# A change to a kernel

A Trainium2 kernel in raw Bass. Each change is traced through the code before it is run; then its result is given, and at the end why.

## The inputs

From the reference program:

~~~python
D_MODEL = 1024
BATCH = 1
SEQ = 128
DEPTH = 2
DEC_BATCH = 1
DEC_SEQ = 128
PAST_LEN = 128
GRID_W = 64
D_CONV = 512
N_HEADS = 8
HEAD_DIM = 64
V_DIM = 2 * HEAD_DIM
ATTN_W = N_HEADS * V_DIM
AXIS_DIM = HEAD_DIM // 2
ROPE_BASE = 10000.0
Q_BLOCK = 128
D_FF = 2816
N_EXPERTS = 8
TOP_K = 2
D_FF_EXPERT = 1408
N_DENSE = (DEPTH + 1) // 2
N_MOE = DEPTH // 2
ALPHA = (2 * DEPTH) ** 0.25
BETA = (8 * DEPTH) ** -0.25
LN_EPS = 1e-5
D_IN = 3 * D_CONV + 3 * ATTN_W + 2 * D_MODEL
IN_SPLITS = [D_CONV, 2 * D_CONV, 3 * D_CONV, 3 * D_CONV + ATTN_W, 3 * D_CONV + 2 * ATTN_W,
             3 * D_CONV + 3 * ATTN_W, 3 * D_CONV + 3 * ATTN_W + D_MODEL]
kernel_name = 'hybrid_diffusion_conv_diffattn_step'
_drawn_inputs = setup_inputs
def setup_inputs(seed: int = 0) -> dict:
    key = jax.random.key(seed)
    ks = iter(jax.random.split(key, 40))
    def nrm(shape, scale):
        return jax.random.normal(next(ks), shape, jnp.float32) * scale
    d = D_MODEL
    return {
        'x_prompt': nrm((BATCH, SEQ, d), 1.0),
        'x_sample': nrm((DEC_BATCH, DEC_SEQ, d), 1.0),
        'cache_k': nrm((DEC_BATCH, DEPTH, N_HEADS, PAST_LEN, V_DIM), 1.0),
        'cache_v': nrm((DEC_BATCH, DEPTH, N_HEADS, PAST_LEN, V_DIM), 1.0),
        'c': nrm((DEC_BATCH, d), 1.0),
        'c_ctx': nrm((d,), 1.0),
        'ln_in_g': 1.0 + nrm((d,), 0.02),
        'ln_in_b': nrm((d,), 0.02),
        'ada_w': nrm((DEPTH, d, 6 * d), 0.5 * d ** -0.5),
        'ada_b': nrm((DEPTH, 6 * d), 0.02),
        'w_in': nrm((DEPTH, d, D_IN), d ** -0.5),
        'conv_w': nrm((DEPTH, 3, D_CONV), 0.5),
        'conv_b': nrm((DEPTH, D_CONV), 0.02),
        'w_conv_out': nrm((DEPTH, D_CONV, d), D_CONV ** -0.5),
        'lam_q1': nrm((DEPTH, HEAD_DIM), 0.1),
        'lam_k1': nrm((DEPTH, HEAD_DIM), 0.1),
        'lam_q2': nrm((DEPTH, HEAD_DIM), 0.1),
        'lam_k2': nrm((DEPTH, HEAD_DIM), 0.1),
        'subln_g': 1.0 + nrm((DEPTH, V_DIM), 0.02),
        'w_attn_out': nrm((DEPTH, ATTN_W, d), ATTN_W ** -0.5),
        'w_out': nrm((DEPTH, d, d), BETA * d ** -0.5),
        'ln1_g': 1.0 + nrm((DEPTH, d), 0.02),
        'ln1_b': nrm((DEPTH, d), 0.02),
        'ln2_g': 1.0 + nrm((DEPTH, d), 0.02),
        'ln2_b': nrm((DEPTH, d), 0.02),
        'ffn_w_gate': nrm((N_DENSE, d, D_FF), d ** -0.5),
        'ffn_w_up': nrm((N_DENSE, d, D_FF), d ** -0.5),
        'ffn_w_down': nrm((N_DENSE, D_FF, d), BETA * D_FF ** -0.5),
        'moe_router': nrm((N_MOE, d, N_EXPERTS), d ** -0.5),
        'moe_w_gate': nrm((N_MOE, N_EXPERTS, d, D_FF_EXPERT), d ** -0.5),
        'moe_w_up': nrm((N_MOE, N_EXPERTS, d, D_FF_EXPERT), d ** -0.5),
        'moe_w_down': nrm((N_MOE, N_EXPERTS, D_FF_EXPERT, d), BETA * D_FF_EXPERT ** -0.5),
    }
def setup_inputs(seed=0):
    import zlib
    import numpy as np
    out = dict(_drawn_inputs(seed))
    spreads = {}
    factors = {'ln_in_b': 2.677,
     'conv_b': 31.312,
     'lam_q1': 7.013,
     'lam_k1': 8.0,
     'lam_q2': 6.765,
     'lam_k2': 8.0,
     'subln_g': 39.687,
     'ln_in_g': 2.774}
    for name, (base, spread) in spreads.items():
        noise = np.random.default_rng([zlib.crc32(name.encode()), seed]).standard_normal(out[name].shape)
        drawn = base * np.exp(spread * noise) if base else spread * noise
        out[name] = __import__('jax').numpy.asarray(drawn.astype(out[name].dtype))
    for name, factor in factors.items():
        out[name] = (out[name] * factor).astype(out[name].dtype)
    return out
~~~

## The kernel

This version passes the check below. Parts that the changes do not touch are left out, as marked.

~~~python
import math
from contextlib import ExitStack
import concourse.bass as bass
from concourse import mybir
F32 = mybir.dt.float32
F32R = mybir.dt.float32r
ALU = mybir.AluOpType
ACT = mybir.ActivationFunctionType
AX_X = mybir.AxisListType.X
P = 128
D = 1024
KD = D // P
T = 128
G = 2
DEPTH = 2
# ... lines 16 to 24 left out
COL = 512
D_IN = 6656
IN_BLOCKS = D_IN // COL
ADA_BLOCKS = 6 * D // COL
QUAD = 4
# ... lines 30 to 34 left out
LATE = 22
OUT_QUAD = 3
WIDE = (COL, COL, FF - 2 * COL)
ALPHA = (2 * DEPTH) ** 0.25
# ... lines 39 to 46 left out
JOBS = HEADS * G
IDLE = 8
PASSES = NE + 3
B_GB, B_GC, B_U, B_Q, B_K, B_V, B_GCONV, B_GATTN = 0, 1, 2, 3, 5, 7, 9, 11
# ... lines 51 to 54 left out
def program(nc, a, out):
    with ExitStack() as ctx:
# ... lines 57 to 72 left out
        ident = sb("ident", [P, P])
# ... lines 74 to 84 left out
        mv = sb("mv", [P, G, 2])
        sd = sb("sd", [P, G + 1])
        rstd = sb("rstd", [P, G])
# ... lines 88 to 96 left out
        end_st = sb("end_st", [P, 2])
# ... lines 98 to 104 left out
        before = sb("before", [P, P])
# ... lines 106 to 116 left out
        bank = [ctx.enter_context(nc.psum_tensor(f"bank{i}", [P, COL], F32)) for i in range(8)]
# ... lines 118 to 123 left out
        gate_bc = [[flat[:, b * 1024:(b + 1) * 1024] for b in bs] for bs in ((B_K, B_K + 1), (B_U, B_GATTN + 1))]
# ... lines 125 to 131 left out
        best_y = [flat[:, b * 1024:(b + 2) * 1024].rearrange("p (g d) -> p g d", g=G) for b in (B_Q, B_V)]
# ... lines 133 to 138 left out
        ln_gb = [flat[:, b * 1024:(b + 2) * 1024].rearrange("p (w d) -> p w d", w=2) for b in (B_GCONV, 0, 0, 0, 0)]
# ... lines 140 to 176 left out
        ld_c, ld_cache, ld_ln = sem("ld_c"), sem("ld_cache"), sem("ld_ln")
        stored, kv_kept = sem("stored"), sem("kv_kept")
        ident_ok, const_ok = sem("ident_ok"), sem("const_ok")
        pool_s, dve_s, act_s = sem("pool_s"), sem("dve_s"), sem("act_s")
# ... lines 181 to 183 left out
        stats_ok, std_ok, nmr_ok, xhat_ok, x_ok = (sem(n) for n in ("stats_ok", "std_ok", "nmr_ok", "xhat_ok", "x_ok"))
# ... lines 185 to 209 left out
        back_sel, back_t, back_ok, rows_summed, back_mm = (
            sem(n) for n in ("back_sel", "back_t", "back_ok", "rows_summed", "back_mm"))
        slot_mm, slot_ok = sem("slot_mm"), sem("slot_ok")
        end_x, end_mean = sem("end_x"), sem("end_mean")
        scaled_ok, rstd_ok, diag_ok, fin_mm, fin_ok = (sem(n) for n in ("scaled_ok", "rstd_ok", "diag_ok", "fin_mm", "fin_ok"))
# ... lines 215 to 273 left out
        late_halves = range(2 * LATE, 2 * DEPTH * ADA_BLOCKS)
# ... lines 275 to 327 left out
        def _(sp):
            def free(i):
                if i >= 2 * SLOTS:
                    kind, n, half = stream[i - 2 * SLOTS]
                    if kind == "ada":
                        sp.wait_ge(ada_sum, 2 * n + half + 1)
                    elif kind == "weights":
                        sp.wait_ge(lo_done, split_count(n, half))
            def fill(r, half, src, k, n):
                dst = raw[:, r, 2 * half * UNIT:2 * half * UNIT + k * n].rearrange("p (k n) -> p k n", n=n)
                sp.dma_start(dst, src).then_inc(raw_in[r][half], 16)
# ... lines 339 to 366 left out
            def expert(q, w, others, others_at=SLOTS):
                for j in range(PER_EXPERT):
                    if j == others_at:
                        others()
                    for half in range(2):
                        s = j % SLOTS
                        sp.wait_ge(lo_done, (q + (j // SLOTS - 1)) * (PARTS * SLOTS) + (PARTS * s + 2 * half + 2))
                        fill(s, half, *pass_part(j, half, *w))
            def x_load(p):
                sp.dma_start(x_slot, x_rows[bass.ds(p * P, P), :]).then_inc(x_in, 16)
            def y_store(p, done):
                sp.wait_ge(y_ok, p * 2 + 2)
                sp.dma_start(y_rows[bass.ds(p * P, P), :], y_slot).then_inc(done, 16)
            def fill_first(n):
                for half in range(2):
# ... lines 382 to 385 left out
                    sp.dma_start(tile.rearrange("p (k n) -> p k n", k=KD),
                                 a["ada_w"][0][:, c0:c0 + COL // 2].rearrange("(k p) n -> p k n", p=P)).then_inc(landed, 16)
            def fill_unit(pos, unit):
# ... lines 389 to 394 left out
                sp.dma_start(raw[:, r, c0:c0 + UNIT].rearrange("p (k n) -> p k n", n=COL), src.rearrange("(k p) n -> p k n", p=P))\
                    .then_inc(raw_in[r][part] if unit % 2 else unit_in[pos][unit // 2], 16)
            for g, name in enumerate(("x_prompt", "x_sample")):
                sp.dma_start(x[:, g, :], a[name][0]).then_inc(ld_x[g], 16)
# ... lines 399 to 402 left out
            for i, (kind, n, half) in enumerate(stream):
                if i < N_FIRST:
                    continue
                free(i)
                r, part, _ = seat(i)
                if kind == "none":
                    sp.sem_inc(raw_in[r][part], 16)
                    continue
# ... lines 411 to 415 left out
            def first_rows():
                sp.wait_ge(x_sent, 16 * 2 * G)
                sp.wait_ge(gx_t, 1)
                x_load(1)
            def one(p, e):
                def between():
                    y_store(p - 1, y_sent)
                    sp.wait_ge(gx_t, p + 1)
                    x_load(p + 1)
                expert(p * Q_EXPERT + q, of(e), between)
            expert(q, of(0), first_rows, 2 * SLOTS)
            sp.wait_ge(plan_ok, 1)
            last_pass = sp.value_load(plan[0:1, 0:1], min_val=NE - 1, max_val=PASSES - 1)
            with sp.Fori(1, last_pass) as p:
                one(p, sp.value_load(plan[0:1, bass.ds(p, 1)], min_val=0, max_val=NE - 1))
# ... lines 431 to 439 stand in the diff
        def _(pool):
            n_self = [0]
            def then(ins):
                n_self[0] += 1
                ins.then_inc(pool_s, 1)
                pool.wait_ge(pool_s, n_self[0])
            def vec(row, src, n):
                pool.dma_start(vec_rows[row:row + n, :], src.rearrange("(n p) -> n p", p=P)).then_inc(ld_vec, 16)
            then(pool.memset(ident[:, :], 0.0))
            then(pool.affine_select(out=ident[:, :], in_=ident[:, :], compare_op=ALU.not_equal, fill=1.0, base=0,
                                    pattern=[[-1, P]], channel_multiplier=1))
            pool.sem_inc(ident_ok, 1)
            then(pool.memset(eps_c[:, :], EPS))
            pool.sem_inc(const_ok, 1)
            pool.wait_ge(rows_clear, 1)
            for l in range(DEPTH):
# ... lines 456 to 469 left out
            then(pool.affine_select(out=before[:, :], in_=all_ones[:, :], compare_op=ALU.is_gt, fill=0.0, base=0,
                                    pattern=[[1, P]], channel_multiplier=-1))
            then(pool.memset(pad[:, :, :], 0.0))
            pool.sem_inc(const_ok, 1)
            def load_ln(n):
                g, b = [(a["ln_in_g"], a["ln_in_b"]), (a["ln1_g"][0], a["ln1_b"][0]), (a["ln2_g"][0], a["ln2_b"][0]),
                        (a["ln1_g"][1], a["ln1_b"][1]), (a["ln2_g"][1], a["ln2_b"][1])][n]
                pool.dma_start(ln_gb[n][:, 0, :], g.unsqueeze(0).to_broadcast([P, D])).then_inc(ld_ln, 16)
                pool.dma_start(ln_gb[n][:, 1, :], b.unsqueeze(0).to_broadcast([P, D])).then_inc(ld_ln, 16)
# ... lines 479 to 483 left out
            def make_x(n):
                pool.wait_ge(ld_ln, 32 * (n + 1))
                for g in range(G):
                    pool.wait_ge(xhat_ok, 2 * (G * n + g + 1))
                    then(pool.tensor_tensor(x[:, g, :], xhat_at[n][:, g, :], ln_gb[n][:, 0, :], ALU.mult))
                    then(pool.tensor_tensor(x[:, g, :], x[:, g, :], ln_gb[n][:, 1, :], ALU.add))
                pool.sem_inc(x_ok, 1)
            for l in range(DEPTH):
                if l:
                    pool.wait_ge(j_sq, JOBS * l)
                for i, name in enumerate(("lam_q1", "lam_k1", "lam_q2", "lam_k2")):
# ... lines 495 to 511 left out
                for n in range(2 * l, 2 * l + gates):
                    if n % 2:
                        pool.wait_ge(merged, 2 * l + 2)
                    for g in range(G):
                        pool.dma_start(gate_bc[n % 2][g], gate_rows[n, g:g + 1, :].to_broadcast([P, D])).then_inc(gate_in[n % 2], 16)
# ... lines 517 to 534 left out
            pool.wait_ge(m_t, 4 * DEPTH)
# ... lines 536 to 543 left out
            pool.wait_ge(gate_row, DEPTH + 1)
            pool.dma_start(gate_rows[3].rearrange("g (k d) -> k g d", d=P),
                           ada_rows[0:KD, 0, G * P:2 * G * P].rearrange("k (g d) -> k g d", d=P)).then_inc(gate_kept, 16)
            pool.wait_ge(gate_kept, 16 * (DEPTH + 1))
            for g in range(G):
                pool.dma_start(gate_bc[1][g], gate_rows[3, g:g + 1, :].to_broadcast([P, D])).then_inc(gate_in[1], 16)
            pool.wait_ge(ld_ln, 32 * 2 * DEPTH)
# ... lines 551 to 555 left out
            pool.sem_inc(x_ok, 1)
# ... lines 557 to 564 left out
        def _(act):
            act_n = [0]
            def then(ins):
                act_n[0] += 1
                ins.then_inc(act_s, 1)
                act.wait_ge(act_s, act_n[0])
            def hi(q, s, units=range(PARTS), kind=FULL):
                for unit in units:
                    at, n = cut(kind, unit)
# ... lines 574 to 578 left out
                    nc.scalar.activation(w_hi[:, unit, 0:n], raw[:, r, at:at + n], ACT.Copy).then_inc(hi_done, 1)
            def ln_std(n, g):
                act.wait_ge(stats_ok, G * n + g + 1)
                nc.scalar.activation(sd[:, g:g + 1], mv[:, g, 1:2], ACT.Sqrt, bias=eps_c[:, 0:1]).then_inc(std_ok, 1)
            def ln_scale(n, g):
# ... lines 584 to 586 left out
                for half in range(2):
                    at = slice(half * COL, (half + 1) * COL)
# ... lines 589 to 596 left out
            def modulated_hi(n, g, half):
# ... lines 598 to 600 left out
                at = slice(4 * half, 4 * half + 4)
                nc.scalar.activation(xT_hi[:, at, g, :], modulated[:, g, at, :], ACT.Copy).then_inc(mod_hi, 1)
# ... lines 603 to 624 left out
            def ada_copy(i):
# ... lines 626 to 628 left out
                nc.scalar.activation(ada_rows[:, ROWS_AT[i], :], bank[ADA][:, :], ACT.Copy).then_inc(ada_out, 1)
            def gates_in_rows(l):
                act.wait_ge(gate_t, l + 1)
                at = slice(0, (2 - l) * G * P)
                nc.scalar.activation(ada_rows[0:KD, 0, at], bank[0][0:KD, at], ACT.Copy).then_inc(gate_row, 1)
# ... lines 634 to 656 left out
            def gathered(p):
                for i in range(2):
                    act.wait_ge(gx_t, p + 1)
                    nc.scalar.activation(xT_hi[:, 4 * i:4 * i + 4, 0, :], four(bank[i]), ACT.Copy).then_inc(gx_hi, 1)
            def one_pass(q, p, last, first=False):
                for j in range(PER_EXPERT):
                    nq, ns, n = q + (j + 1) // SLOTS, (j + 1) % SLOTS, (PASS_KINDS + [FULL])[j + 1]
                    ahead = j < PER_EXPERT - 1 or not last
                    if j in (5, 6, 7):
# ... lines 666 to 668 left out
                        nc.scalar.activation(hT_hi[:, k0:k1, 0, :], bank[4 + c % 2][:, 0:(k1 - k0) * T].rearrange("p (k t) -> p k t", t=T),
                                             ACT.Copy).then_inc(hT_hi_ok, 1)
                    if ahead:
                        hi(nq, ns, (0, 1), n)
                    if j == 4 and first:
                        act.wait_ge(gate_t, DEPTH + 1)
                        nc.scalar.activation(ada_rows[0:KD, 0, G * P:2 * G * P], bank[5][0:KD, 0:G * P], ACT.Copy).then_inc(gate_row, 1)
# ... lines 676 to 681 left out
                    if j == 8:
# ... lines 683 to 687 left out
                        nc.scalar.activation(y_slot[:, 0:COL], bank[6][:, :], ACT.Copy).then_inc(y_ok, 1)
# ... lines 689 to 695 left out
                    if j == 8:
                        multiplied(act, q + j // SLOTS, j % SLOTS)
                        nc.scalar.activation(y_slot[:, COL:2 * COL], bank[7][:, :], ACT.Copy).then_inc(y_ok, 1)
                    if j == 4 and last:
                        act.sem_inc(rows_go, 1)
# ... lines 701 to 707 left out
            act.dma_start(bias_rows[0:DEPTH * 6 * KD, :], a["ada_b"].rearrange("l (n p) -> (l n) p", p=P)).then_inc(ld_first, 16)
# ... lines 709 to 719 left out
            at = G * (QUAD - 1)
            nc.scalar.activation(cond_st[:, :, at:at + G], cond[:, :, :].rearrange("p g k -> p k g"), ACT.Copy).then_inc(silu_ok, 1)
            def first_unit_hi(n):
# ... lines 723 to 730 left out
                nc.scalar.activation(w_hi[:, n % PARTS, :], raw[:, r, c0:c0 + UNIT], ACT.Copy).then_inc(hi_done, 1)
            def first_modulated(i):
# ... lines 733 to 739 left out
                for g, done in enumerate((first_act, first_dve)):
                    act.wait_ge(done, i + 1)
                    nc.scalar.activation(xT_hi[:, ks, g, :], modulated[:, g, ks, :], ACT.Copy).then_inc(first_hi, 1)
# ... lines 743 to 749 left out
            for l in range(DEPTH):
                q0 = turn0[l]
                def evacuated(pos, as_is=False):
# ... lines 753 to 757 left out
                    if b < B_GCONV:
                        if b == B_GB:
                            act.wait_ge(x_ok, 2 * l + 1)
                        nc.scalar.activation(blk(b, 0), banks[0][:, :], ACT.Copy).then_inc(in_out0, 1)
                    elif as_is:
                        for g, kept in enumerate((in_out0, in_out1)):
                            nc.scalar.activation(blk(b, g), banks[g][:, :], ACT.Copy).then_inc(kept, 1)
# ... lines 765 to 767 left out
                def conv_part(c):
                    act.wait_ge(conv_f, KC * l + c + 1)
                    nc.scalar.activation(hT_hi[:, c, :, :], conv_res(c), ACT.Copy).then_inc(conv_hi, 1)
                def qk_kept(j):
# ... lines 772 to 775 left out
                    nc.scalar.activation(qkT[:, j % 2, 0:n], bank[QK][:, 0:n], ACT.Copy).then_inc(j_qkT, 1)
# ... lines 777 to 791 left out
                def heads_std(half):
                    act.wait_ge(j_sq, JOBS * l + JOBS // 2 * (half + 1))
                    at = slice(JOBS // 2 * half, JOBS // 2 * (half + 1))
                    nc.scalar.activation(osd[:, at], osq[:, at], ACT.Sqrt, bias=eps_c[:, 0:1], scale=1.0 / VD).then_inc(osd_ok, 1)
                def heads_turned(some):
                    for i in some:
                        act.wait_ge(oT_t, 4 * l + i + 1)
                        k0 = 4 - 4 * (i // 2)
                        nc.scalar.activation(hT_hi[:, k0:k0 + 4, i % 2, :], four(bank[i % 2]), ACT.Copy,
                                             scale=sublng[:, l:l + 1]).then_inc(oT_hi, 1)
# ... lines 802 to 806 left out
                for tick in ticks(l):
# ... lines 808 to 824 left out
                    if tick == STEP0[l] + 2 * JOBS and l == 0:
                        for g, kept in enumerate((in_out0, in_out1)):
# ... lines 827 to 847 left out
                else:
                    act.wait_ge(slot_mm, 1)
                    nc.scalar.activation(slot_no, bank[2][:, P:2 * P], ACT.Copy).then_inc(slot_ok, 1)
# ... lines 851 to 853 left out
                if l == 0:
                    for e in range(DENSE_PARTS):
                        expert(q0 + e * Q_EXPERT, e, e + 1 == DENSE_PARTS)
                    nc.scalar.activation(sd[:, G:G + 1], eps_c[:, 0:1], ACT.Sqrt)
                    to_next(2, turn0[1])
                else:
                    for i, b in enumerate((6, 7, 4, 5)):
                        act.wait_ge(xt_t, i + 1)
                        nc.scalar.activation(tokens[:, i // 2, i % 2 * COL:(i % 2 + 1) * COL], bank[b][:, :], ACT.Copy)\
# ... lines 863 to 867 left out
                    act.sem_inc(y_sent, 16)
                    for i, picked in enumerate((sel_half, gx_t)):
                        act.wait_ge(picked, 1)
                        nc.scalar.activation(xT_hi[:, 4 * i:4 * i + 4, 0, :], four(bank[i]), ACT.Copy).then_inc(gx_hi, 1)
# ... lines 872 to 877 left out
                    nc.scalar.activation(sd[:, G:G + 1], eps_c[:, 0:1], ACT.Sqrt)
                    act.wait_ge(end_x, 1)
                    nc.scalar.activation(best_y[1][:, 0, :], x[:, 0, :], ACT.Copy, scale=-1.0 / D,
                                         accum_out=end_st[:, 0:1]).then_inc(end_mean, 1)
                    act.wait_ge(end_mean, 1)
# ... lines 883 to 895 stand in the diff
            V = nc.vector
            def then(ins):
                dve_n[0] += 1
                ins.then_inc(dve_s, 1)
                dve.wait_ge(dve_s, dve_n[0])
            def lo(q, s, units=range(PARTS), kind=FULL):
                for unit in units:
                    at, n = cut(kind, unit)
                    r, half, _ = ring(q, s, unit // 2)
                    dve.wait_ge(hi_done, q * (PARTS * SLOTS) + (PARTS * s + unit + 1))
                    at += half * 2 * UNIT
                    V.tensor_tensor(w_lo[:, unit, 0:n], raw[:, r, at:at + n], w_hi[:, unit, 0:n].bitcast(F32),
                                    ALU.subtract).then_inc(lo_done, 1)
            def statistics(g):
                for half in range(2):
                    ins = V.bn_stats(st[:, g, half, :], x[:, g, half * COL:(half + 1) * COL])
                then(ins)
                V.bn_aggr(mv[:, g, :], st[:, g, :, :].rearrange("p a b -> p (a b)")).then_inc(stats_ok, 1)
            def scales(n, g):
                dve.wait_ge(std_ok, G * n + g + 1)
                then(V.reciprocal(rstd[:, g:g + 1], sd[:, g:g + 1]))
                V.scalar_tensor_tensor(out=nmr[:, g:g + 1], in0=mv[:, g, 0:1], scalar=-1.0, in1=rstd[:, g:g + 1],
# ... lines 918 to 924 left out
            def modulated_rests(n, g, half):
                dve.wait_ge(mod_hi, 2 * (G * (n - 1) + g) + half + 1)
                at = slice(4 * half, 4 * half + 4)
                V.tensor_tensor(xT_lo[:, at, g, :], modulated[:, g, at, :], xT_hi[:, at, g, :].bitcast(F32), ALU.subtract)\
                    .then_inc(mod_ok, 1)
            def residual_norm(n, q):
                dve.wait_ge(gate_in[n % 2], 16 * G * (n // 2 + 1))
                dve.wait_ge(x_ok, n + 1)
                def gated(g, half):
                    bc = gate_bc[n % 2][g][:, half * COL:(half + 1) * COL]
                    then(V.tensor_tensor(bc, bank[4 + 2 * g + half][:, :], bc, ALU.mult))
                def added(g, half):
                    at = slice(half * COL, (half + 1) * COL)
                    then(V.scalar_tensor_tensor(out=x[:, g, at], in0=x[:, g, at], scalar=ALPHA, in1=gate_bc[n % 2][g][:, at],
                                                op0=ALU.mult, op1=ALU.add))
                def half_statistics(g, half):
                    then(V.bn_stats(st[:, g, half, :], x[:, g, half * COL:(half + 1) * COL]))
                    if half:
                        V.bn_aggr(mv[:, g, :], st[:, g, :, :].rearrange("p a b -> p (a b)")).then_inc(stats_ok, 1)
                for half in range(2):
                    dve.wait_ge(group_out, 2 * n + half + 1)
                    gated(0, half)
                    added(0, half)
                    half_statistics(0, half)
                scales(n + 1, 0)
                if n < 2 * DEPTH - 2:
# ... lines 951 to 1006 left out
            def route():
# ... lines 1008 to 1023 left out
                dve.sem_inc(mask_ok, 1)
                then(V.tensor_tensor(rs[:, 2, :], rs[:, 1, :], rs[:, 0, :], ALU.subtract))
                dve.sem_inc(r_max, 1)
# ... lines 1027 to 1062 left out
            def passes():
# ... lines 1064 to 1066 left out
                for i in range(PASSES - NE):
                    then(V.scalar_tensor_tensor(out=chosen, in0=rank, scalar=float(i), in1=wide[:, 0, NE:2 * NE], op0=ALU.is_equal, op1=ALU.mult))
                    then(V.tensor_tensor_reduce(out=junk, in0=chosen, in1=iota[:, :], scale=1.0, scalar=float(NE), op0=ALU.mult,
                                                op1=ALU.add, accum_out=plan_f[:, NE + i:NE + i + 1]))
                then(V.tensor_copy(plan[:, :], plan_f[:, :]))
                dve.sem_inc(plan_ok, 1)
# ... lines 1073 to 1078 left out
            def gathered(p, halves=range(2)):
                for i in halves:
                    dve.wait_ge(gx_hi, p * 2 + (i + 1))
                    V.tensor_tensor(xT_lo[:, 4 * i:4 * i + 4, 0, :], four(bank[i]),
                                    xT_hi[:, 4 * i:4 * i + 4, 0, :].bitcast(F32), ALU.subtract).then_inc(gx_ok, 1)
# ... lines 1084 to 1091 left out
            def one_pass(q, p, last, between={}):
                for j in range(PER_EXPERT):
                    nq, ns, n = q + (j + 1) // SLOTS, (j + 1) % SLOTS, (PASS_KINDS + [FULL])[j + 1]
                    ahead = j < PER_EXPERT - 1 or not last
                    if j in (5, 6, 7):
# ... lines 1097 to 1099 left out
                        V.tensor_tensor(hT_lo[:, k0:k1, 0, :], bank[4 + c % 2][:, 0:(k1 - k0) * T].rearrange("p (k t) -> p k t", t=T),
                                        hT_hi[:, k0:k1, 0, :].bitcast(F32), ALU.subtract).then_inc(hT_ok, 1)
# ... lines 1102 to 1117 left out
            def expert_residual_norm(n):
                dve.wait_ge(gate_in[n % 2], 16 * G * (n // 2 + 1))
                dve.wait_ge(x_ok, n + 1)
                for g in range(G):
                    dve.wait_ge(y_in[1][g], 16)
# ... lines 1123 to 1156 stand in the diff
                t4 = [rope_t[:, i * 256:(i + 1) * 256].rearrange("p (m c i) -> p m c i", c=2, i=16) for i in range(4)]
                cos = rope[:, 0, :].rearrange("p (c i) -> p c i", c=2).unsqueeze(1).to_broadcast([P, 8, 2, 16])
                sin = rope[:, 1, :].rearrange("p (c i) -> p c i", c=2).unsqueeze(1).to_broadcast([P, 8, 2, 16])
                return x1, x2, t4, cos, sin
            def rotate_products(b):
# ... lines 1162 to 1166 left out
            def rotate_sums(b):
                x1, x2, t4, _, _ = rotated(b)
                V.tensor_tensor(x1, t4[0], t4[1], ALU.subtract)
# ... lines 1170 to 1175 left out
            def ada_keep(i, cols):
# ... lines 1177 to 1182 left out
                dve.sem_inc(ada_kept, 1)
# ... lines 1184 to 1187 left out
            def first_keep(i):
# ... lines 1189 to 1192 left out
                dve.sem_inc(ada_kept, 1)
            def first_coefficients(i):
                ks = slice(2 * i, 2 * i + 2)
# ... lines 1196 to 1200 left out
                dve.sem_inc(first_coef, 1)
            def first_unit_lo(n):
# ... lines 1203 to 1206 left out
                V.tensor_tensor(w_lo[:, n % PARTS, :], raw[:, r, c0:c0 + UNIT], w_hi[:, n % PARTS, :].bitcast(F32),
                                ALU.subtract).then_inc(lo_done, 1)
# ... lines 1209 to 1225 left out
            V.bn_aggr(mv[:, 1, :], st[:, 1, :, :].rearrange("p a b -> p (a b)")).then_inc(stats_ok, 1)
# ... lines 1227 to 1229 left out
            for half in range(2):
                at = slice(half * COL, (half + 1) * COL)
                V.tensor_scalar(xhat_at[0][:, 1, at], x[:, 1, at], rstd[:, 1:2], nmr[:, 1:2], ALU.mult, ALU.add).then_inc(xhat_ok, 1)
# ... lines 1233 to 1239 left out
            def x_step(n, step):
                g, w = divmod(step, 2)
                if step == 0:
                    dve.wait_ge(ld_ln, 32 * (n + 1))
                    dve.wait_ge(xhat_ok, 2 * G * (n + 1))
                then(V.tensor_tensor(x[:, g, :], x[:, g, :] if w else xhat_at[n][:, g, :], ln_gb[n][:, w, :], ALU.add if w else ALU.mult))
            for i in range(FIRST):
                for n in ((), (3,), (6,), (9,))[i]:
                    first_unit_lo(n)
                if i == 2:
                    dve.wait_ge(vec_t, 2)
                    then(V.tensor_copy(vecT[:, :], bank[2][:, P:2 * P]))
                    dve.sem_inc(vec_ok, 1)
# ... lines 1253 to 1266 left out
            def coefficients(n):
# ... lines 1268 to 1274 left out
                dve.sem_inc(coef_ok, 1)
            for l in range(DEPTH):
                q0 = turn0[l]
                def evacuated(pos):
# ... lines 1279 to 1283 left out
                    if b == B_GB:
                        dve.wait_ge(x_ok, 2 * l + 1)
# ... lines 1286 to 1307 left out
                def heads_scaled(half):
                    at = slice(JOBS // 2 * half, JOBS // 2 * (half + 1))
# ... lines 1310 to 1312 left out
                    V.tensor_tensor(o, o, ors[:, at].unsqueeze(2).to_broadcast([P, 8, VD]), ALU.mult).then_inc(on_ok, 1)
                def heads_rests(some):
                    for i in some:
                        dve.wait_ge(oT_hi, 4 * l + i + 1)
                        k0 = 4 - 4 * (i // 2)
                        at = (slice(None), slice(k0, k0 + 4), i % 2, slice(None))
                        V.scalar_tensor_tensor(out=hT_lo[at], in0=four(bank[i % 2]), scalar=sublng[:, l:l + 1],
                                               in1=hT_hi[at].bitcast(F32), op0=ALU.mult, op1=ALU.subtract).then_inc(oT_ok, 1)
# ... lines 1321 to 1342 left out
                for tick in ticks(l):
                    pos, unit = divmod(tick - 1, PARTS)
                    if tick == (FIRST_TICK if l == 0 else 3):
                        dve.wait_ge(ld_lam, 64 * (l + 1))
                        for i in range(2):
                            ins = V.tensor_tensor_reduce(out=lamv[:, 2 * i, :], in0=lamv[:, 2 * i, :], in1=lamv[:, 2 * i + 1, :],
                                                         scale=1.0, scalar=0.0, op0=ALU.mult, op1=ALU.add,
# ... lines 1350 to 1375 left out
                    if tick - (1 if l == 0 and tick < 18 else 2) in turned_by:
                        rotate_sums(ORDER_IN[turned_by[tick - (1 if l == 0 and tick < 18 else 2)]])
                        dve.sem_inc(roped, 1)
                    if tick in X_AT[l]:
                        x_step(2 * l, X_AT[l][tick])
                        if X_AT[l][tick] == 2 * G - 1:
                            dve.sem_inc(x_ok, 1)
                    if tick == GCU_AT:
# ... lines 1384 to 1386 left out
                        dve.sem_inc(gcu_ok, 1)
# ... lines 1388 to 1411 left out
                def merged_rests(some):
                    for i in some:
                        dve.wait_ge(m_hi, 4 * l + i + 1)
                        at = (slice(None), slice(4 * (i // 2), 4 * (i // 2) + 4), i % 2, slice(None))
                        V.tensor_tensor(xT_lo[at], four(bank[i % 2]), xT_hi[at].bitcast(F32), ALU.subtract).then_inc(m_ok, 1)
# ... lines 1417 to 1451 left out
        def _(pe):
# ... lines 1453 to 1460 left out
            def idle_products(n, b=2):
                for i in range(n):
                    ins = pe.matmul(bank[b][:, :], idle[:, 0:P], idle[:, :], start=i == 0, stop=i == n - 1)
                return ins
# ... lines 1465 to 1591 left out
            def one_pass(q, p, first, last):
# ... lines 1593 to 1599 left out
                for j in range(2 * CHUNKS):
# ... lines 1601 to 1618 left out
                    if j == 5 and first:
                        pe.wait_ge(gate_row, DEPTH + 1)
# ... lines 1621 to 1642 left out
            pe.sem_inc(parts_free, PARTS)
            pe.wait_ge(ident_ok, 1)
            pe.wait_ge(ld_c, 32)
            pe.transpose(bank[7][:, 0:P], c_rows, ident[:, :]).then_inc(c_t, 1)
            def ada_half(h):
                b, half = h // 2, h % 2
                v = b % QUAD
                if b < LATE:
                    r, seat_half, turn = seat(place["ada", b, half])
                    tiles = [raw[:, r, (4 * seat_half + j) * COL:(4 * seat_half + j + 1) * COL] for j in range(4)]
                    landed, count = raw_in[r][seat_half], turn * 16
                else:
                    i_late = h - 2 * LATE
                    tiles = [late_part(i_late, j) for j in range(4)]
                    landed, count = late_in[i_late], 16 * len(late_home[i_late])
                i = [b0 <= b < b1 for b0, b1 in GROUPS].index(True)
                if b == GROUPS[i][0] and half == 0 and b:
                    pe.wait_ge(ada_out, i)
                pe.wait_ge(landed, count)
                at = G * (QUAD - 1 - v)
                for j in range(4):
                    ins = pe.matmul(bank[ADA][32 * j:32 * j + 32, :], cond_st[:, 4 * half + j, at:at + 32], tiles[j],
                                    start=b == GROUPS[i][0] and half == 0, stop=b == GROUPS[i][1] - 1 and half == 1)
                ins.then_inc(ada_sum, 1)
# ... lines 1667 to 1682 left out
            def first_halves(i):
                at, w = G * (QUAD - 1 - i), COL // 2
# ... lines 1685 to 1696 left out
            pe.transpose(bank[6][:, P:2 * P], bias_rows, ident[:, :]).then_inc(vec_t, 1)
# ... lines 1698 to 1704 left out
            for n in range(FIRST_UNITS):
                pos, unit = first_unit(n)
                first_multiplied(n)
                if n == FIRST_POS:
                    pe.wait_ge(ld_vec, 16 * N_VEC)
                    pe.transpose(bank[2][:, P:2 * P], vec_rows, ident[:, :]).then_inc(vec_t, 1)
# ... lines 1711 to 1717 left out
            for l in range(DEPTH):
# ... lines 1719 to 1807 left out
                def out_pair(i):
                    for h in out_halves(i) if l == 0 else ():
                        ada_half(h)
                def turn_heads(some):
                    for i in some:
                        pe.wait_ge(on_ok, 2 * l + i // 2 + 1)
                        for k in range(4):
                            ins = pe.transpose(bank[i % 2][:, k * T:(k + 1) * T], head(B_Q, 4 * i + k), ident[:, :])
                        ins.then_inc(oT_t, 1)
                def turn_merged(some):
                    for i in some:
# ... lines 1819 to 1821 left out
                        for k in range(4):
                            ins = pe.transpose(bank[i % 2][:, k * T:(k + 1) * T],
                                               work[:, B_GCONV + i // 2, (i % 2) * COL + k * P:(i % 2) * COL + (k + 1) * P], ident[:, :])
# ... lines 1825 to 1853 left out
                if l:
                    pe.matmul(bank[2][:, P:2 * P], all_ones[:, :], before[:, :], start=True, stop=False)
                    pe.matmul(bank[2][:, P:2 * P], all_ones[:, :], ident[:, :], start=False, stop=True).then_inc(slot_mm, 1)
                pe.wait_ge(m_ok, 4 * l + 4)
                if l == 0:
                    ada_turn(group_of(OUT_QUAD), bank[2][:, :])
                rows_by_group(q0 + 1, 2, xT_hi, xT_lo, 4, 8)
# ... lines 1861 to 1868 stand in the diff
                        expert(q0 + e * Q_EXPERT, e, e == 0, e == DENSE_PARTS - 1, None if e else 1)
                else:
                    def routed(g, half):
                        pe.wait_ge((mod_act, mod_dve)[half], G * 2 + g + 1)
                        for k in range(4 * half, 4 * half + 4):
# ... lines 1874 to 1876 left out
                    def tokens_turned(g, half):
                        for k in range(4):
                            ins = pe.transpose(bank[(6, 4)[g] + half][:, k * T:(k + 1) * T], modulated[:, g, 4 * half + k, :], ident[:, :])
# ... lines 1880 to 1882 left out
                    transpose_xhat(3, 1)
                    routed(0, 1)
                    tokens_turned(0, 0)
                    routed(1, 0)
                    routed(1, 1).then_inc(r_col, 1)
# ... lines 1888 to 1894 stand in the diff
                        for t, (m, g) in enumerate(terms):
                            ins = pe.matmul(bank[2][:, 64 + i * NE:64 + (i + 1) * NE], m[:, :], one_hot[:, g, :],
                                            start=t == 0, stop=t == len(terms) - 1)
                    ins.then_inc(pos_mm, 1)
                    pe.wait_ge(xt_ok, 2)
# ... lines 1900 to 1906 stand in the diff
                        for g in range(G):
                            ins = pe.matmul(bank[k // 4][:, (k % 4) * T:(k % 4 + 1) * T], tokens[:, g, k * P:(k + 1) * P],
                                            first_sel[:, g, :], start=g == 0, stop=g == G - 1)
                        if k == KD // 2 - 1:
                            ins.then_inc(sel_half, 1)
# ... lines 1912 to 1919 left out
                    for g in range(G):
                        pe.wait_ge(rows_summed, g + 1)
                        for half in range(2):
                            o = bank[2 * g + half][:, :]
                            pe.matmul(o, ident[:, :], best_y[0][:, g, half * COL:(half + 1) * COL], start=True, stop=False)
                            if g == 0:
                                pe.wait_ge(y_ok, last_pass * 2 + (half + 1))
                            pe.matmul(o, last_selT[:, g, :], y_slot[:, half * COL:(half + 1) * COL], start=False, stop=True)\
                                .then_inc(back_mm, 1)
                    pe.wait_ge(ld_ln, 32 * (2 * DEPTH + 1))
# ... lines 1930 to 1940 stand in the diff
        "ln1_g", "ln1_b", "ln2_g", "ln2_b", "ffn_w_gate", "ffn_w_up", "ffn_w_down", "moe_router", "moe_w_gate",
        "moe_w_up", "moe_w_down"]
_OUTS = [(1, T, D), (1, T, D), (1, DEPTH, HEADS, T, VD), (1, DEPTH, HEADS, T, VD)]
def rope_table():
    import numpy as np
# ... lines 1946 to 1951 left out
def kernel(**inputs):
# ... lines 1953 to 1961 left out
    outs = [nc.dram_tensor(f"out_{i}", s, F32, kind="ExternalOutput").ap() for i, s in enumerate(_OUTS)]
# ... lines 1963 to 1965 left out
~~~

## The check

Each version is built for the chip and then run in the instruction-level simulator with its race detector on. The run must end, and the outputs must be finite and agree with the reference within bounds. A version can fail by a data race, a semaphore race, a deadlock, NaN or inf, wrong values, a read of memory that it has not written, or a refusal by the build. The simulator fills memory that was never written with NaN and refuses most reads of bytes that still belong to an earlier tile.

## Change 1, to the kernel above

~~~diff
--- before.py
+++ after.py
@@ -431,9 +431,10 @@
             expert(last_pass * Q_EXPERT + q, of(sp.value_load(plan[0:1, bass.ds(last_pass, 1)], min_val=0, max_val=NE - 1)),
                    lambda: y_store(last_pass - 1, y_kept))
             for half in range(2):
-                for g, done in enumerate((fin_ok, x_ok)):
-                    sp.wait_ge(done, 2 * DEPTH * g + half + 1)
-                    sp.dma_start(out[g][0][:, half * COL:(half + 1) * COL], x[:, g, half * COL:(half + 1) * COL]).then_inc(stored, 16)
+                sp.wait_ge(fin_ok, half + 1)
+                sp.dma_start(out[0][0][:, half * COL:(half + 1) * COL], x[:, 0, half * COL:(half + 1) * COL]).then_inc(stored, 16)
+            sp.wait_ge(x_ok, 2 * DEPTH + 2)
+            sp.dma_start(out[1][0][:, COL:2 * COL], x[:, 1, COL:2 * COL]).then_inc(stored, 16)
             sp.wait_ge(kv_kept, 64 * DEPTH)
             sp.wait_ge(stored, 16 * 2 * G)
         @block.gpsimd
@@ -883,13 +884,15 @@
                     then(nc.scalar.activation(best_y[1][:, 0, :], x[:, 0, :], ACT.Square, bias=end_st[:, 0:1],
                                               accum_out=end_st[:, 1:2]))
                     nc.scalar.activation(sd[:, 0:1], end_st[:, 1:2], ACT.Sqrt, bias=eps_c[:, 0:1], scale=1.0 / D).then_inc(std_ok, 1)
+                    act.wait_ge(rstd_ok, 1)
+                    nc.scalar.activation(before[:, :], ident[:, :], ACT.Copy, scale=rstd[:, 0:1]).then_inc(diag_ok, 1)
                     act.wait_ge(stats_ok, 2 * DEPTH * G + 1)
                     nc.scalar.activation(sd[:, 1:2], mv[:, 1, 1:2], ACT.Sqrt, bias=eps_c[:, 0:1]).then_inc(std_ok, 1)
-                    act.wait_ge(rstd_ok, 1)
-                    nc.scalar.activation(before[:, :], ident[:, :], ACT.Copy, scale=rstd[:, 0:1]).then_inc(diag_ok, 1)
                     for half in range(2):
                         act.wait_ge(fin_mm, half + 1)
                         nc.scalar.activation(x[:, 0, half * COL:(half + 1) * COL], bank[4 + half][:, :], ACT.Copy).then_inc(fin_ok, 1)
+                    act.wait_ge(x_ok, 2 * DEPTH + 1)
+                    act.dma_start(out[1][0][:, 0:COL], x[:, 1, 0:COL]).then_inc(stored, 16)
         @block.vector
         def _(dve):
             dve_n = [0]
@@ -1123,34 +1126,35 @@
                     dve.wait_ge(y_gated, g + 1)
                     V.scalar_tensor_tensor(out=best_y[0][:, g, :], in0=best_y[1][:, g, :], scalar=rs[:, 4, g:g + 1],
                                            in1=best_y[0][:, g, :], op0=ALU.mult, op1=ALU.add).then_inc(rows_summed, 1)
-                for g in range(G):
-                    for half in range(2):
-                        dve.wait_ge(back_mm, 2 * g + half + 1)
-                        at = slice(half * COL, (half + 1) * COL)
-                        ins = V.tensor_tensor(gate_bc[n % 2][g][:, at], bank[2 * g + half][:, :], gate_bc[n % 2][g][:, at], ALU.mult)
-                    then(ins)
-                    then(V.scalar_tensor_tensor(out=x[:, g, :], in0=x[:, g, :], scalar=ALPHA, in1=gate_bc[n % 2][g],
-                                                op0=ALU.mult, op1=ALU.add))
-                    if g:
-                        statistics(g)
-                    else:
-                        dve.sem_inc(end_x, 1)
+                def gated(g, half):
+                    dve.wait_ge(back_mm, 2 * g + half + 1)
+                    at = slice(half * COL, (half + 1) * COL)
+                    then(V.tensor_tensor(gate_bc[n % 2][g][:, at], bank[2 * g + half][:, :], gate_bc[n % 2][g][:, at], ALU.mult))
+                def added(g):
+                    return V.scalar_tensor_tensor(out=x[:, g, :], in0=x[:, g, :], scalar=ALPHA, in1=gate_bc[n % 2][g],
+                                                  op0=ALU.mult, op1=ALU.add)
+                gated(0, 0)
+                gated(0, 1)
+                added(0).then_inc(end_x, 1)
+                gated(1, 0)
+                dve.wait_ge(ld_ln, 32 * (2 * DEPTH + 1))
                 dve.wait_ge(end_mean, 1)
-                dve.wait_ge(ld_ln, 32 * (2 * DEPTH + 1))
-                for g in range(G):
-                    dve.wait_ge(std_ok, G * (n + 1) + g + 1)
-                    ins = V.reciprocal(rstd[:, g:g + 1], sd[:, g:g + 1])
-                    if g == 0:
-                        ins.then_inc(rstd_ok, 1)
-                    then(V.scalar_tensor_tensor(out=x[:, g, :], in0=x[:, g, :], scalar=mv[:, 1, 0:1] if g else end_st[:, 0:1],
-                                                in1=ln_gb[2 * DEPTH][:, 0, :], op0=ALU.subtract if g else ALU.add, op1=ALU.mult))
-                    if g == 0:
-                        dve.sem_inc(scaled_ok, 1)
-                        continue
-                    for half in range(2):
-                        at = slice(half * COL, (half + 1) * COL)
-                        V.scalar_tensor_tensor(out=x[:, g, at], in0=x[:, g, at], scalar=rstd[:, g:g + 1], in1=ln_gb[2 * DEPTH][:, 1, at],
-                                               op0=ALU.mult, op1=ALU.add).then_inc(x_ok, 1)
+                V.scalar_tensor_tensor(out=best_y[0][:, 0, :], in0=x[:, 0, :], scalar=end_st[:, 0:1], in1=ln_gb[2 * DEPTH][:, 0, :],
+                                       op0=ALU.add, op1=ALU.mult).then_inc(scaled_ok, 1)
+                gated(1, 1)
+                dve.wait_ge(std_ok, G * (n + 1) + 1)
+                V.reciprocal(rstd[:, 0:1], sd[:, 0:1]).then_inc(rstd_ok, 1)
+                then(added(1))
+                statistics(1)
+                dve.wait_ge(stats_ok, 2 * DEPTH * G + 1)
+                then(V.scalar_tensor_tensor(out=x[:, 1, :], in0=x[:, 1, :], scalar=mv[:, 1, 0:1], in1=ln_gb[2 * DEPTH][:, 0, :],
+                                            op0=ALU.subtract, op1=ALU.mult))
+                dve.wait_ge(std_ok, G * (n + 1) + 2)
+                then(V.reciprocal(rstd[:, 1:2], sd[:, 1:2]))
+                for half in range(2):
+                    at = slice(half * COL, (half + 1) * COL)
+                    V.scalar_tensor_tensor(out=x[:, 1, at], in0=x[:, 1, at], scalar=rstd[:, 1:2], in1=ln_gb[2 * DEPTH][:, 1, at],
+                                           op0=ALU.mult, op1=ALU.add).then_inc(x_ok, 1)
             def rotated(b):
                 v = blk(b, 1).rearrange("p (m c h i) -> p m c h i", c=2, h=2, i=16)
                 x1, x2 = v[:, :, :, 0, :], v[:, :, :, 1, :]
@@ -1861,8 +1865,8 @@
                 q0 += 2
                 transpose_xhat(2 * l + 1, 0)
                 if l:
-                    for n_half in late_halves[0:2]:
-                        ada_half(n_half)
+                    ada_half(late_halves[0])
+                    idle_products(IDLE - 2)
                     pe.wait_ge(slot_ok, 1)
                 if l == 0:
                     for e in range(DENSE_PARTS):
@@ -1888,7 +1892,7 @@
                     tokens_turned(0, 1)
                     tokens_turned(1, 0)
                     tokens_turned(1, 1)
-                    for n_half in late_halves[2:4]:
+                    for n_half in late_halves[1:3]:
                         ada_half(n_half)
                     pe.wait_ge(mask_ok, 1)
                     for i, terms in enumerate((((before, 0),), ((all_ones, 0), (before, 1)))):
@@ -1900,7 +1904,7 @@
                     for g in range(G):
                         ins = pe.matmul(bank[6][:, 0:NE], all_ones[:, :], one_hot[:, g, :], start=g == 0, stop=g == G - 1)
                     ins.then_inc(pos_mm, 1)
-                    idle_products(3, 0)
+                    ada_half(late_halves[3])
                     pe.wait_ge(xt_ok, 2 * G)
                     pe.wait_ge(sel_ok, 1)
                     for k in range(KD):
@@ -1930,11 +1934,10 @@
                     for half in range(2):
                         pe.matmul(bank[4 + half][:, :], all_ones[0:1, :], ln_gb[2 * DEPTH][0:1, 1, half * COL:(half + 1) * COL],
                                   start=True, stop=False)
-                    idle_products(16, 6)
                     pe.wait_ge(diag_ok, 1)
                     pe.wait_ge(scaled_ok, 1)
                     for half in range(2):
-                        pe.matmul(bank[4 + half][:, :], before[:, :], x[:, 0, half * COL:(half + 1) * COL], start=False, stop=True)\
+                        pe.matmul(bank[4 + half][:, :], before[:, :], best_y[0][:, 0, half * COL:(half + 1) * COL], start=False, stop=True)\
                             .then_inc(fin_mm, 1)
 _INS = ["x_prompt", "x_sample", "cache_k", "cache_v", "c", "c_ctx", "ln_in_g", "ln_in_b", "ada_w", "ada_b", "w_in",
         "conv_w", "conv_b", "w_conv_out", "lam_q1", "lam_k1", "lam_q2", "lam_k2", "subln_g", "w_attn_out", "w_out",
~~~

### Trace

1. The hunks in order.
- SP tail: `out[0]` halves wait on `fin_ok`. `out[1]` right half waits for `x_ok` 6. The left half leaves SP.
- ACT tail: the `before` scaling (`diag_ok`) moves ahead of the second Sqrt. A DMA of `x[:, 1, 0:COL]` is added, with `x_ok` 5 and `stored`.
- DVE `expert_residual_norm`: products are split into `gated`/`added`. The g=0 scaled row goes to `best_y[0][:, 0, :]`, not `x`. Waits move among `end_x`, `end_mean`, `std_ok`, `stats_ok`.
- PE, layer 1: `late_halves[0:2]` becomes `[0]` plus `idle_products(6)` into bank 2.
- PE: `[2:4]` becomes `[1:3]`.
- PE: `idle_products(3, 0)` becomes `ada_half(late_halves[3])`.
- PE end: 16 idle products into bank 6 go, and the last matmul reads `best_y[0][:, 0, ...]`.

2. Does `stored` still total 64? SP issues halves 0 and 1 of `out[0]` (32) and one half of `out[1]` (16); ACT issues the other (16). That is 64 = `16 * 2 * G`, so only the full sum meets the wait. The old code waited for `x_ok` values `2 * DEPTH * g + half + 1`, which for g=1 are 5 and 6, matching the new 5 (ACT) and 6 (SP). Columns 0:512 and 512:1024 are each stored once. ACT may issue DMAs; it already does for `bias_rows`.

3. DVE, first half. `gated(0, 0)` waits for `back_mm` 1 and `gated(0, 1)` for 2, each closed by `then`. `added(0).then_inc(end_x, 1)` has no self-wait. Next is `gated(1, 0)`, which touches `gate_bc[1][1]` (block 12) and bank 2, while `added(0)` uses `gate_bc[1][0]` (block 2) and `x[:, 0, :]`: disjoint. Is the later DVE read of `x[:, 0, :]` ordered after `added(0)`? ACT waits for `end_x` 1, makes the mean and increments `end_mean`, and DVE waits for that. This chain covers the read after write, which the Trainium skill's Vector engine page says a DRAIN alone does not make safe.

4. `best_y[0][:, 0, :]`: who still reads it? It is flat block 3 (`B_Q`); `ln_gb[4]` is blocks 0 and 1, and ACT's scratch `best_y[1][:, 0, :]` is block 7. Its last PE readers are the ident matmuls for g=0. Each stands before the second matmul of its half, which increments `back_mm`; DVE passed `back_mm` 2 before overwriting. The new PE read waits for `scaled_ok` 1, carried by the writing instruction. The type already served as a moving operand beside `ident`. The row is written whole before it is read.

5. `x[:, 0, :]` now stays intact. ACT's Square reads it while DVE's scaled product reads it: two reads. ACT overwrites it after `fin_mm`, which follows `scaled_ok`, so DVE's read is done. ACT's own Square is finished through `then`. SP stores after `fin_ok` 1 and 2.

6. Can ACT and DVE block each other? ACT: `end_x`, `end_mean`, Square, `std_ok` 9, then a wait for `rstd_ok`. DVE: `gated(1, 1)` needs `back_mm` 4, from PE alone, whose remaining g=1 wait is `rows_summed` 2, already issued. Then `std_ok` 9, reciprocal, `rstd_ok`. ACT writes `before`, then waits for `stats_ok` 9. DVE runs `added(1)`, `statistics(1)` (8 + 1 = 9) and waits for 9 itself. ACT gives `std_ok` 10; DVE takes 10. PE's `diag_ok` comes from ACT before the `stats_ok` wait. No cycle.

7. g=1 on DVE: both `gated` products are waited on, and `then(added(1))` precedes `bn_stats`. The `stats_ok` wait makes `mv[:, 1, 0:1]` visible. The product is followed by `then`, as is `rstd[:, 1:2]`, before the halves that give `x_ok` 5 and 6. `ln_gb[4]` is covered by the `ld_ln` 160 wait, raised before its first read.

8. `before` is rewritten sooner. Its PE readers (the slot matmul and position matmuls) precede `back_mm` in PE order, and `back_mm` leads through `end_x`, `std_ok` and `rstd_ok` to the write. Ordered.

9. `idle_products(6)` writes all of `bank[2]`, and `pe.wait_ge(slot_ok, 1)` stands after it. ACT reads `bank[2][:, P:2 * P]` after `slot_mm`. Is that read finished first? Between the slot matmuls and the idle ones PE runs `rows_by_group` and `transpose_xhat(3, 0)`, which needs the normalised rows. These need `group_out`, DVE statistics, then ACT's `ln_std` for norm 3. On ACT the slot copy is printed ahead of three left-out lines and the layer's expert part. If `ln_std` and `ln_scale` stand in those lines, the Trainium skill's PSUM page, which gives ScalarE a strict FIFO, puts the copy before `std_ok` and so before the transposes. `ln_std` cannot finish before rows that PE computes after `slot_mm`. The calls and the transpose's wait are left out; the chain is probable, not shown. Broken, it would be a race on bank 2.

10. The late halves: `range(44, 48)`, so 44 runs first, then 45 and 46, then 47: all four, in order, each once. `ada_sum` grows in the same order, and `stop` still falls on the last half. Could a consumer of `ada_sum` 48 block PE's wait for `mask_ok` or `xt_ok` 2? ACT's token copies open its branch, ahead of the left-out lines that may hold `ada_copy`. `gate_row` `DEPTH + 1` belongs to the first pass, at `j == 4`. No printed line makes `mask_ok` depend on half 47.

11. Halves 45 and 47 read `late_part` tiles later than before. Could another engine overwrite those homes meanwhile? `late_home` is left out, so that stays open; no printed write is shown to hit it. Bank `ADA` holds an open group over this stretch; printed matmuls there use banks 2, 4, 5, 6 and 7. The constant is left out.

12. Removing the 16 idle products drops no wait; `diag_ok` and `scaled_ok` remain. The accumulation in banks 4 and 5 opens with `start=True` on the bias row and closes with the `before` matmul, no other start between.

13. Weighing: the rewritten tail is closed line by line, including semaphore totals. The riskiest new access is the idle write of bank 2 ahead of the `slot_ok` wait, closed most likely by ACT's queue order through norm 3 to `transpose_xhat(3, 0)`. Next is the later read of the late tiles. A pass is forecast, with a race the likeliest failure.

Verdict before the run: it passes the check (chance of passing: 73 in 100).

### Result

The version passed the check.

## Why change 1 passed

A near version failed with a data race:

~~~text
RaceCondition: Single-core race (core 0)
READ(x) without proper synchronization with prior op WRITE(x) which is DVE instruction #1258, but this READ is only synchronized with DVE instructions through #1256.
Prior Instruction I-5029 : DVE TensorScalarPtr wait:S[end_mean]>=1 out=[dt.float32@x_set:[[2048, 128], [1, 1024]]] in=[dt.float32@x_set:[[2048, 128], [1, 1024]], dt.float32@end_st_set:[[2, 128], [1, 1]], dt.float32@work_set:[[13312, 128], [1, 1024]]] op0=AluOpType.add reverse0=False op1=AluOpType.mult reverse1=False apply_transpose=False is_tensor_scalar_addr=False is_scalar_tensor_tensor=True is_tensor_tensor_scan=False negate_second_output=False  update:S[scaled_ok]++1
[cut]
~~~

From that version to this one:

~~~diff
--- before.py
+++ after.py
@@ -1140,5 +1140,5 @@
                 dve.wait_ge(ld_ln, 32 * (2 * DEPTH + 1))
                 dve.wait_ge(end_mean, 1)
-                V.scalar_tensor_tensor(out=x[:, 0, :], in0=x[:, 0, :], scalar=end_st[:, 0:1], in1=ln_gb[2 * DEPTH][:, 0, :],
+                V.scalar_tensor_tensor(out=best_y[0][:, 0, :], in0=x[:, 0, :], scalar=end_st[:, 0:1], in1=ln_gb[2 * DEPTH][:, 0, :],
                                        op0=ALU.add, op1=ALU.mult).then_inc(scaled_ok, 1)
                 gated(1, 1)
@@ -1938,5 +1938,5 @@
                     pe.wait_ge(scaled_ok, 1)
                     for half in range(2):
-                        pe.matmul(bank[4 + half][:, :], before[:, :], x[:, 0, half * COL:(half + 1) * COL], start=False, stop=True)\
+                        pe.matmul(bank[4 + half][:, :], before[:, :], best_y[0][:, 0, half * COL:(half + 1) * COL], start=False, stop=True)\
                             .then_inc(fin_mm, 1)
 _INS = ["x_prompt", "x_sample", "cache_k", "cache_v", "c", "c_ctx", "ln_in_g", "ln_in_b", "ada_w", "ada_b", "w_in",
~~~

The easiest place to break is the scaled g=0 row. DVE issues it once `end_mean` is 1. ACT then runs a Square that reads `x[:, 0, :]`, and nothing between `end_mean` and that product makes DVE wait for the Square.

The near version wrote the product in place, `out=x[:, 0, :]`. Its message names that write (wait `end_mean`, update `scaled_ok`) and a later READ of `x` synchronized with DVE only through #1256, while the write is #1258. The reader's id is cut. It is likely ACT's Square, which follows `end_mean` and precedes any wait on a later DVE increment.

In the passing version the product goes to `out=best_y[0][:, 0, :]`, and the matmul reads the same place, so Square and product both only read `x[:, 0, :]`. The kernel before the change wrote in place safely, because DVE first waited `std_ok`, which ACT raises after `then` closed the Square.

The new destination is free: the ident matmuls that read it precede, in PE order, the matmuls whose `back_mm` DVE awaited. PE's new read waits `scaled_ok`. The rule is the checker's, seen in the message: conflicting accesses on two engines need a semaphore chain.

The trace in hindsight. The forecast was right. Step 5 decided it: Square and the scaled product are "two reads" of `x[:, 0, :]`; step 4 closed the new buffer through `back_mm` and `scaled_ok`.

Recounts hold: `stored` 64, `stats_ok` 9, `std_ok` 9 and 10, `x_ok` 5 and 6, `ld_ln` 160, late halves 44 to 47. 

Step 9 rested on left-out ACT lines for the bank 2 read, and step 11 on the left-out `late_home` and the bank constant; step 10 partly on the unseen `ada_copy`. The pass settles these doubts for the checker, not for the chip. Step 13 ranked the bank 2 write riskiest, while the near version's run points to the scaled row.

To carry over. When a wait is moved below an in-place update, check which other engine may still be reading the old contents under the earlier wait alone; either a wait or a separate destination must cover that read.
